# A change to a kernel

A Trainium2 kernel in raw Bass. Each change is traced through the code before it is run; then its result is given, and at the end why.

## The inputs

From the reference program:

~~~python
D_MODEL = 1024
BATCH = 1
SEQ = 512
DEPTH = 2
DEC_BATCH = 1
DEC_SEQ = 64
PAST_LEN = 1024
CHUNK = 64
N_AB = (DEPTH + 1) // 2
N_S5 = DEPTH // 2
LRU_WIDTH = D_MODEL // 2
LRU_HEADS = 8
LRU_HEAD_DIM = LRU_WIDTH // LRU_HEADS
CONV_WIDTH = 4
RG_C = 8.0
HG_WIDTH = D_MODEL // 2
HG_HEADS = 4
HG_DK = HG_WIDTH // HG_HEADS
HG_DV = HG_WIDTH // HG_HEADS
HG_BLOCK = 16
RMS_EPS = 1e-6
S5_WIDTH = D_MODEL
S5_GROUP = 16
S5_GROUPS = S5_WIDTH // S5_GROUP
S5_STATE = 64
N_EXPERTS = 16
N_EXPERT_GROUPS = 4
EXPERTS_PER_GROUP = N_EXPERTS // N_EXPERT_GROUPS
TOP_K = 2
D_EXPERT = 512
ALPHA = (2.0 * DEPTH) ** 0.25
BETA = (8.0 * DEPTH) ** -0.25
LN_EPS = 1e-5
D_IN_AB = 2 * LRU_WIDTH + 4 * HG_WIDTH
AB_SPLITS = [LRU_WIDTH, 2 * LRU_WIDTH, 2 * LRU_WIDTH + HG_WIDTH,
             2 * LRU_WIDTH + 2 * HG_WIDTH, 2 * LRU_WIDTH + 3 * HG_WIDTH]
kernel_name = 'hybrid_rglru_hgrn2_s5_moe_stream_step'
F32 = jnp.float32
~~~

## The kernel

This version passes the check below. Parts that the changes do not touch are left out, as marked.

~~~python
import concourse.bass as bass
from concourse import mybir
from contextlib import ExitStack
F32 = mybir.dt.float32
F32R = mybir.dt.float32r
I32 = mybir.dt.int32
U32 = mybir.dt.uint32
ALU = mybir.AluOpType
ACT = mybir.ActivationFunctionType
AX_X = mybir.AxisListType.X
P = 128
D = 1024
KT = D // P
T_PROMPT, T_SAMPLE = 512, 64
T = T_PROMPT + T_SAMPLE
TT = 120
TILES = [(t, min(TT, T - t)) for t in range(0, T, TT)]
NT = len(TILES)
HALF = T // 2
# ... lines 20 to 29 left out
QUAD = 4 * BLK
NQ = T // QUAD
NQ_P = T_PROMPT // QUAD
# ... lines 33 to 39 left out
CAP = 96
# ... lines 41 to 43 left out
CHUNK = 4096
SB0 = 16512
RAW_AT = [SB0, SB0 + 16384]
SPL_AT = [SB0 + 32768, SB0 + 65536]
FT_AT = SB0 + 98304
YT_AT = FT_AT + 2 * KT * T * 4
XTOK_AT = YT_AT + 2 * KT * T * 4
TEMP_AT = XTOK_AT + NT * D * 4
SB_END = 229344
def stream_kernel(nc, a, o):
    with ExitStack() as ctx:
        taken = [TEMP_AT]
        def at(name, shape, offset, dt=F32):
            return nc.alloc_sbuf_tensor_at(name, shape, dt, offset=offset)
# ... lines 58 to 67 left out
        ps = ctx.enter_context(nc.psum_tensor("ps", [P, 8, 512], F32))
        raw = [at(f"raw{i}", [P, CHUNK], RAW_AT[i]) for i in range(2)]
# ... lines 70 to 73 left out
        yt_hi = at("yt_hi", [P, KT, T], YT_AT, F32R)
        yt_lo = at("yt_lo", [P, KT, T], YT_AT + 4 * KT * T, F32R)
        xtok = at("xtok", [P, NT, D], XTOK_AT)
        ident = small("ident", P)
# ... lines 78 to 198 left out
        xg = nc.dram_tensor("xg", (ROUNDS_MAX * SLOTS, D), F32, kind="Internal").ap()
        yg = nc.dram_tensor("yg", (ROUNDS_MAX * SLOTS, D), F32, kind="Internal").ap()
        S = {}
        def s(name):
            if name not in S:
                S[name] = sem(name)
            return S[name]
# ... lines 206 to 217 left out
        count = [0, 0]
# ... lines 219 to 247 left out
        def ln_stats(dve, link, tag, i, x=None):
            v, n = nc.vector, TILES[i][1]
            st, mv = lnst[0:n, i % 2], lnmv[0:n, i % 2]
# ... lines 251 to 476 left out
        def experts_sp(sp_, l, table=None):
# ... lines 478 to 481 left out
            def fetch(home, q, e):
                src = w3[q][:, e:e + 1] if isinstance(e, int) else w3[q][:, bass.ds(e, 1)]
                src = src.rearrange("p e k n -> p (e k) n")
                sp_.dma_start(raw[home][:].rearrange("p (k n) -> p k n", k=src.shape[1]), src
                              ).then_inc(s(f"ld{home}" + L), 16)
            def up_weights(q, e):
                sp_.wait_ge(s(f"lo{q}" + L), e)
                fetch(q, q, e)
            def down_weights(e, odd=None):
                if not (isinstance(e, int) and e < 2):
# ... lines 492 to 498 stand in the diff
            sp_.wait_ge(*mixed[l])
            if table:
                sp_.wait_ge(s("s5_par"), PAR_TAB)
            down_weights(0)
# ... lines 503 to 509 left out
            with nc.Fori(2, E // 2, engines=[sp_.engine], hint_back_edge=True) as pair:
                for odd in range(2):
                    down_weights(2 * pair - 1 + odd, 1 - odd)
                    up_weights(0, 2 * pair + odd)
# ... lines 514 to 522 left out
        def experts_pool(pool, l):
            L = f"_{l}"
            def load_x(it):
                pool.wait_ge(s("p_xt" + L), it)
                rows = xg[bass.ds(it * CAP, CAP)] if not isinstance(it, int) else xg[it * CAP:it * CAP + CAP]
                pool.dma_start(xe[0:CAP, :], rows).then_inc(s("xe" + L), 16)
            def store_y(it):
                pool.wait_ge(s("y_ev" + L), it + 1)
                rows = yg[bass.ds((it + 1) * CAP - CAP, CAP)] if not isinstance(it, int) else yg[it * CAP:it * CAP + CAP]
# ... lines 532 to 547 left out
        def experts_act(act, l, early=None):
            L, sa = f"_{l}", nc.scalar
            def hi(q, it, done, landed=16, pair=None, odd=None):
                home = down_home(it, odd) if q == 2 else q
                if q == 2 and pair is None and isinstance(it, int):
                    pair = it // 2
# ... lines 554 to 872 left out
        def store_tokens(sp_, tag):
            yp, ys = o["y_prompt"][0], o["y_sample"][0]
            for i, (t0, n) in enumerate(TILES):
# ... lines 876 to 881 left out
                for r, m, rows in parts:
                    sp_.dma_start(rows, xtok[r:r + m, i, :]).then_inc(s("res_landed"), 16)
            sp_.wait_ge(s("res_landed"), 32 * (NT + 1))
        G, SP_, GC, CL = 64, 64, 16, 8
        NC_P, NC_S = T_PROMPT // CL, T_SAMPLE // CL
        NCH = NC_P + NC_S
        PAIRS = G // 2
        ar0 = SB0
        LEVELS = 2
        S_AT = NC_P + 2 ** LEVELS
        SLOTS_Z = S_AT + NC_S + 1
# ... lines 893 to 919 stand in the diff
        ox = at("s5_o", [P, 2, CL + 1, PAIRS, GC], FT_AT)
        q_at = [FT_AT]
        def early(name, shape, parts=P, dt=F32):
            n = 4
            for c in shape:
                n *= c
            x = at(name, [P] + shape, q_at[0], dt)
            q_at[0] += -(-n // 32) * 32
            assert q_at[0] <= YT_AT, name
# ... lines 929 to 934 left out
        pw = early("s5_pw", [2, CL + 1, PAIRS])
# ... lines 936 to 947 left out
        x_d = nc.dram_tensor("x_d", (SPILLED * P, D), F32, kind="Internal").ap()
# ... lines 949 to 956 left out
        w_tmp0_at = taken[0]
        w_tmp0 = small("s5_wtmp0", QT * CL * GC)
        bb_at = taken[0]
        N_BB = 2 * PAIRS * GC
        bb_pr = at("s5_bbpr", [P, N_BB + 2 * CL * PAIRS], bb_at)
        bb = bb_pr[:, 0:N_BB].rearrange("p (r a c) -> p r a c", r=2, c=GC)
        pr_ = bb_pr[:, N_BB:N_BB + 2 * CL * PAIRS].rearrange("p (r s a) -> p r s a", r=2, a=PAIRS)
        taken[0] += 4 * N_BB
        bd_at = taken[0]
        bd = small("s5_bd", [2, PAIRS, 2 * GC])
        w_tmp = [w_tmp0, at("s5_wtmp1", [P, QT * CL * GC], bd_at + 4096)]
        s0dk = small("s5_s0dk", 3 * PAIRS)
        taken[0] = bd_at + 8192 + 512
        pole24 = small("s5_pole24", [LEVELS, 2, 2, PAIRS])
# ... lines 971 to 977 stand in the diff
        eye = at("s5_eye", [P, GC], DEYE_AT + 4 * PAIRS * GC)
        dk = at("s5_dk", [P, PAIRS], DEYE_AT + 4 * PAIRS * GC + 64)
        assert DEYE_AT + 4 * PAIRS * GC + 64 + 128 <= FT_AT
        poles = [pole1[:]] + [pole24[:, lv] for lv in range(LEVELS)]
        STF_AT = YT_AT + 8 * CHUNK - 2816
        stf = at("s5_stf", [P, 4, P], STF_AT)
        J_AT = STF_AT - 4864
# ... lines 985 to 1000 stand in the diff
                   wos[:, :, 512:D], wos[:, :, D + 512:2 * D]]
        def half_of(h_):
            return slice(CHUNK // 2 * h_, CHUNK // 2 * h_ + CHUNK // 2)
        def s5_split(c, h_):
            return 10 + 2 * c + h_ + 1
        def pairs_of(x):
# ... lines 1007 to 1015 stand in the diff
        def poles_in(sp_):
            sp_.wait_ge(s("z"), 24)
            for dst, src in ((q["are"], pairs_of(a["s5_a_re"][0])), (q["aim"], pairs_of(a["s5_a_im"][0])),
# ... lines 1019 to 1023 left out
                sp_.dma_start(dst, src).then_inc(s("s5_par"), 16)
        def table_out(sp_):
            sp_.wait_ge(s("prep"), 3)
            sp_.dma_start(tab_d, tab[:]).then_inc(s("s5_par"), 16)
        def s5_sp(sp_):
            def load(c):
                if c >= 2:
                    sp_.wait_ge(s("lo_done"), s5_split(3 if c == 5 else 1, 1))
                r_ = raw_slot[c]
                sp_.dma_start(raw_of[c][:].rearrange("p (k n) -> p k n", n=512), chunks1[c]).then_inc(s(f"w_landed{r_}"), 16)
# ... lines 1034 to 1037 left out
            sp_.wait_ge(s("lo_done"), s5_split(1, 1))
            def c_rows(ri, nm):
                c_src = a[f"s5_c_{nm}"][0].rearrange("(q j b) c p -> q b j c p", b=2, j=8)
                for qq in range(4):
                    for b in range(2):
                        sp_.dma_start(craw[:, ri, qq, 64 * b:64 * b + 64], c_src[qq, b]).then_inc(s("s5_bc"), 16)
            def table(dst, first, last):
                sp_.dma_start(dst, tab_d[:, TAB[first].start:TAB[last].stop]).then_inc(s("s5_par"), 16)
            def u_store(m):
                sp_.wait_ge(s("ub"), KT + m + 1)
                sp_.dma_start(u_d[m], ub[:, m]).then_inc(s(f"u_out{u_batch(m) % 2}"), 16)
            def u_load(b):
                m0_, m1_ = U_BATCH[b]
                sp_.wait_ge(s(f"u_out{b % 2}"), 16 * (m1_ - m0_) + (16 * U_BATCH[0][1] if b == 2 else 0))
                rows = u_d.rearrange("m (g c) s n -> s c (m g) n", c=GC)
                for st in range(CL):
                    sp_.dma_start(ut[GC * st:GC * st + GC, 8 * m0_:8 * m1_, :], rows[st, :, 8 * m0_:8 * m1_]
                                  ).then_inc(s(f"ut{b}"), 16)
            sp_.wait_ge(s("ub"), 1)
# ... lines 1057 to 1063 stand in the diff
            for i in range(SPILLED):
# ... lines 1065 to 1098 stand in the diff
        def pairs_half(half):
            return slice(PAIRS // 2 * half, PAIRS // 2 * half + PAIRS // 2)
        def o_turn(t):
            pairs, r_ = slice(QT * (t // 2), QT * (t // 2) + QT), t % 2
            shape = [P, CL, QT, GC]
            c_of = lambda table: table[:, r_, pairs].rearrange("p (x a) c -> p x a c", x=1).to_broadcast(shape)
            p_of = lambda part: pf[:, part, :, pairs].rearrange("p s (a x) -> p s a x", x=1).to_broadcast(shape)
            return ox[:, r_, 1:CL + 1, pairs], (c_of(ct), p_of(0)), (c_of(ctn), p_of(1))
        def w_done(t):
            first, last = [part for part in W_PARTS if part[0] <= t < part[1]][0]
            return 3 * first + (3 * (t - first) + 5 if t < last - 1 else 3 * (last - first))
        W_PARTS = ((0, 8),)
        W_ALL = w_done(7)
# ... lines 1112 to 1121 stand in the diff
            g2 = 2 * GC
            g.tensor_tensor(eye[0:g2, :], ident[0:g2, 0:GC], ident[0:g2, GC:g2], ALU.add).then_inc(s("s5_pool"), 1)
            pool.wait_ge(s("s5_pool"), 1)
            d_eye = d_eye_[0:g2]
            g.tensor_tensor(d_eye, dk[0:g2, :].rearrange("p (a x) -> p a x", x=1).to_broadcast([g2, PAIRS, GC]),
                            eye[0:g2, :].rearrange("p (x c) -> p x c", x=1).to_broadcast([g2, PAIRS, GC]),
                            ALU.mult).then_inc(s("s5_pool"), 1)
            pool.wait_ge(s("x_done"), 16)
            g.memset(mm_[:, G // 2:G], 0.0).then_inc(s("m_zero"), 1)
            for half in range(2):
                pool.wait_ge(s("s5_pool"), 2 + half)
                pool.wait_ge(s("s5_drain"), 16 + 4 * half + 4)
# ... lines 1134 to 1145 stand in the diff
            act.wait_ge(s(f"w_landed{raw_slot[c]}"), count[raw_slot[c]] + 16 * (c // 2 + 1))
            if c == 4:
                act.wait_ge(s("lo_done"), s5_split(2, 1))
            if c == 5:
                act.wait_ge(s("y"), Y_U + NT)
            for h_ in range(2):
                sa.activation(whi_s5[split_slot[c]][:, half_of(h_)], raw_of[c][:, half_of(h_)],
                              ACT.Copy).then_inc(s("hi_done"), 1)
        def poles_act(act):
            sa = nc.scalar
            act.wait_ge(s("s5d"), 1)
            sa.activation(qdt[:, 1, :], qdt[:, 0, :], ACT.Tanh, scale=0.5).then_inc(s("s5a"), 1)
            act.wait_ge(s("s5d"), 2)
            sa.activation(q["t"], q["x"], ACT.Tanh, scale=0.5).then_inc(s("s5a"), 1)
            act.wait_ge(s("s5d"), 3)
            sa.activation(q["sn"], q["r"], ACT.Sin).then_inc(s("s5a"), 1)
            sa.activation(q["sh"], q["r"], ACT.Sin, scale=0.5).then_inc(s("s5a"), 1)
        def poles_out_of_psum(act):
            sa = nc.scalar
            act.wait_ge(s("s5_pt"), 1)
            sa.activation(tab[:, TAB["s0"]], ps[:, 7, 4 * PAIRS:6 * PAIRS], ACT.Copy)
            sa.activation(tab[0:2 * GC, TAB["dk"]], ps[0:2 * GC, 7, 6 * PAIRS:7 * PAIRS], ACT.Copy)
            sa.activation(t4[:].rearrange("p a b -> p (a b)"), ps[:, 7, 0:4 * PAIRS], ACT.Copy).then_inc(s("s5a"), 1)
        def s5_act(act):
            sa = nc.scalar
            hi = lambda c: s5_hi(act, c)
            def x_hi(i):
                t0, n = TILES[i]
                for hf_ in range(2):
                    act.wait_ge(s("xt"), 2 * NT + 2 * i + hf_ + 1)
                    sa.activation(ft_hi[:, 4 * hf_:4 * hf_ + 4, t0:t0 + n],
                                  ps[:, 4 + 2 * (i % 2) + hf_, :].rearrange("p (k t) -> p k t", t=P)[:, :, 0:n],
                                  ACT.Copy).then_inc(s("xt_hi"), 1)
            hi(1)
            def u_out(i):
                half, m = i // KT, i % KT
# ... lines 1182 to 1189 stand in the diff
                x_hi(i)
            combine_act(act, 0, behind_norm)
            for i in range(5, N_U - 1):
                u_out(i)
            act.wait_ge(s("s5_par"), PAR_OUT)
            act.wait_ge(s("s5_pt"), 2)
            for part, at_, sign in ((0, ct[:, 0], 1.0), (1, ct[:, 1], -1.0), (1, ctn[:, 0], -1.0), (0, ctn[:, 1], -1.0)):
                ins = sa.activation(at_.rearrange("p a b -> p (a b)"), ps[:, 5 + part, :], ACT.Copy, scale=sign)
            ins.then_inc(s("s5a"), 1)
            u_out(N_U - 1)
            act.wait_ge(s("y"), Y_U)
            act.wait_ge(s("s5_par"), PAR_A)
            sa.activation(dk[:], s0dk[:, 2 * PAIRS:3 * PAIRS], ACT.Copy)
            sa.activation(zst[:, S_AT].rearrange("p a b -> p (a b)"), s0_in, ACT.Copy).then_inc(s("s5a"), 1)
            act.wait_ge(s("s5a"), 6)
            sa.activation(ox[:, :, 0], ct[:], ACT.Copy).then_inc(s("s5a"), 1)
            def w_out_of_psum(quarter):
                for t in (2 * quarter, 2 * quarter + 1):
                    for h_ in range(2):
                        i = 2 * t + h_
                        act.wait_ge(s("s5_fill"), i + 1)
                        p0 = QT * quarter + 4 * h_
                        sa.activation(wl[:, t % 2, p0:p0 + 4, :].rearrange("p a b -> p (a b)"), ps[:, 3 + i % 2, :],
                                      ACT.Copy).then_inc(s("s5_drain"), 1)
            def x_in(quarter):
# ... lines 1215 to 1223 stand in the diff
            for quarter in range(4):
                if quarter < 3:
                    w_out_of_psum(quarter + 1)
                x_in(quarter)
            act.wait_ge(s("bd"), 1)
            for b in range(2):
                r_ = slice(64 * b, 64 * b + 64)
                sa.activation(bd[r_, :, :, GC * b:GC * b + GC], bb[r_], ACT.Copy).then_inc(s("bd"), 1)
            act.wait_ge(s("x_done"), 16)
            sa.activation(mm_[:, 0:G // 2], ident[:].rearrange("p (x c) -> p x c", x=1).to_broadcast([P, G // 2, P]),
                          ACT.Copy, scale=0.0).then_inc(s("m_zero"), 1)
            for i in range(8):
# ... lines 1236 to 1280 stand in the diff
                for i, (t0, n) in enumerate(TILES):
                    j = NT * ph + i
                    if ph and i >= 2:
                        x1t_copy(act, 1, i - 1)
# ... lines 1285 to 1287 left out
                    sa.activation(sg[j % 2][0:n, :], ps[0:n, 2 * (j % 2) + 1, :], ACT.Sigmoid).then_inc(s("sg"), 1)
                    if ph and i == 1:
                        x1t_copy(act, 1, 0)
                    if ph:
                        ln_act(act, "mix1", [i])
                if ph == 0:
                    hi(5)
        def s5_lo(dve, c):
            tt, k = nc.vector.tensor_tensor, split_slot[c]
            for h_ in range(2):
                dve.wait_ge(s("hi_done"), s5_split(c, h_))
                tt(wlo_s5[k][:, half_of(h_)], raw_of[c][:, half_of(h_)], whi_s5[k][:, half_of(h_)].bitcast(F32),
                   ALU.subtract).then_inc(s("lo_done"), 1)
        def poles_dve(dve, link):
            v = nc.vector
            tt, ts = v.tensor_tensor, v.tensor_scalar
            M, A_, S_ = ALU.mult, ALU.add, ALU.subtract
# ... lines 1305 to 1360 left out
        def inputs_dve(dve, link):
            v, tt, M, A_, S_ = nc.vector, nc.vector.tensor_tensor, ALU.mult, ALU.add, ALU.subtract
# ... lines 1363 to 1371 left out
        def powers_dve(dve, link):
            v, tt, M, A_, S_ = nc.vector, nc.vector.tensor_tensor, ALU.mult, ALU.add, ALU.subtract
# ... lines 1374 to 1390 left out
        def table_dve(dve, link):
            v, tt, ts = nc.vector, nc.vector.tensor_tensor, nc.vector.tensor_scalar
            M, A_, S_ = ALU.mult, ALU.add, ALU.subtract
# ... lines 1394 to 1414 left out
        def s5_dve(dve, link, split_lo):
# ... lines 1416 to 1431 left out
            M, A_, S_ = ALU.mult, ALU.add, ALU.subtract
            dve.wait_ge(s("s5_par"), PAR_A)
            def w_products(t):
                pairs, ri = slice(QT * (t // 2), QT * (t // 2) + QT), t % 2
                shape = [P, QT, CL, GC]
                b_r, b_i = (bb[:, r_, pairs].rearrange("p a (x c) -> p a x c", x=1).to_broadcast(shape) for r_ in range(2))
                p_of = lambda r_: pr_[:, r_, :, pairs].rearrange("p s (a x) -> p a s x", x=1).to_broadcast(shape)
# ... lines 1439 to 1443 left out
                tt(w_tmp[t % 2][:].rearrange("p (a s c) -> p a s c", a=QT, c=GC), b_i, p_of(1 - ri), M).then_inc(s("w_m"), 1)
            def w_sum(t):
                dve.wait_ge(s("w_m"), 3 * t + 2)
                tt(wt[t][:], wt[t][:], w_tmp[t % 2][:].rearrange("p (a s c) -> p a s c", a=QT, c=GC),
                   S_ if t % 2 == 0 else A_).then_inc(s("w_m"), 1)
# ... lines 1449 to 1457 left out
            def o_products(p):
                dst, first, second = o_place(p)
                tmp = o_half(p)
                if p == 0:
# ... lines 1462 to 1467 stand in the diff
                tt(tmp, *second, M).then_inc(s("o_c"), 1)
            def o_sum(p):
                dst, tmp = o_place(p)[0], o_half(p)
                dve.wait_ge(s("o_c"), o_done_no(p) - 1 - (p < O_TURNS - 1))
                tt(dst, dst, tmp, A_).then_inc(s("o_c"), 1)
            def o_half(p):
                return o_pair[p % 2].rearrange("p (s a c) -> p s a c", s=CL, c=GC)
            def o_turns(p0, p1):
# ... lines 1476 to 1479 left out
                if p1 == O_TURNS:
# ... lines 1481 to 1483 left out
            def join(lv, first, c):
                pairs, step = slice(QP * c, QP * c + QP), 2 << lv
# ... lines 1486 to 1502 left out
            for m in range(Z_STEPS):
# ... lines 1504 to 1506 left out
                if m:
                    dve.wait_ge(s("z_done"), m)
# ... lines 1509 to 1515 left out
                tt(z1, z1, tmp[:, :, :, 1], A_).then_inc(s("z_done"), 1)
            def between(c):
                dve.wait_ge(s("z_done"), Z_STEPS + c)
                for lv in reversed(range(LEVELS)):
                    ins = join(lv, 1 << lv, c)
                    if lv:
                        link(ins)
                ins.then_inc(s("z_done"), 1)
# ... lines 1524 to 1540 stand in the diff
            for ph in range(2):
                if ph:
                    lo(5)
                for i, (t0, n) in enumerate(TILES):
                    j = NT * ph + i
                    dve.wait_ge(s("sg"), j + 1)
                    x = xtok[0:n, i, 512 * ph:512 * ph + 512]
# ... lines 1548 to 1551 left out
                    if ph:
                        dve.wait_ge(s("mix1_glu"), 2 * j + 2)
                        ln_dve(dve, link, "mix1", i)
        def poles_turned(pe):
# ... lines 1556 to 1559 left out
            te.transpose(ps[0:2 * GC, 7, 6 * PAIRS:7 * PAIRS], qd, ident[0:PAIRS, 0:PAIRS]).then_inc(s("s5_pt"), 1)
        def s5_pe(pe, mm3):
# ... lines 1562 to 1572 left out
            def u_product(i):
                half, m = i // KT, i % KT
                tk, cols = slice(HALF * half, HALF * half + HALF), slice(P * (m % 4), P * (m % 4) + P)
# ... lines 1576 to 1578 left out
                if i >= 4:
                    pe.wait_ge(s("ub"), i - 3)
                pe.wait_ge(s("x_split"), NT + (3 if half == 0 else NT))
                for k in range(KT):
                    if half == 0 and m % 4 == 0 and k in (0, KT // 2):
                        pe.wait_ge(s("lo_done"), s5_split(m // 4, k // (KT // 2)))
# ... lines 1585 to 1593 stand in the diff
                    wl_ = wlo_s5[slots[half]][:].rearrange("p (k n) -> p k n", n=512)
                    for k in range(KT):
                        if k in (0, KT // 2):
# ... lines 1597 to 1603 stand in the diff
                u_product(i)
                if i in (2, 4):
                    x_transpose(3 + (i == 4))
                if i == N_U - 4:
                    pe.wait_ge(s("x_split"), 2 * NT)
                    pe.wait_ge(s("s5_bc"), 16 * 16)
                    for ri in range(2):
                        for qq in range(4):
                            ins = te.transpose(ps[:, 5 + ri, P * qq:P * qq + P], craw[:, ri, qq, :], ident[:])
                    ins.then_inc(s("s5_pt"), 1)
            pe.wait_ge(s("ub"), N_U)
            pe.wait_ge(s("s5a"), 6)
            def w_transposes(quarter):
                for t in (2 * quarter, 2 * quarter + 1):
                    pe.wait_ge(s("w_m"), w_done(t))
                    for i in (2 * t, 2 * t + 1):
                        if i >= 2:
                            pe.wait_ge(s("s5_drain"), i - 1)
                        for j in range(4):
                            ins = te.transpose(ps[:, 3 + i % 2, P * j:P * j + P],
                                               wt[t][:, 4 * (i % 2) + j].rearrange("p a b -> p (a b)"), ident[:])
                        ins.then_inc(s("s5_fill"), 1)
            def x_products(quarter):
                pe.wait_ge(s("s5_drain"), 4 * quarter + 4)
                pe.wait_ge(s(f"ut{u_batch(2 * quarter + 1)}"), 16 * CL)
                for i in range(4 * quarter, 4 * quarter + 4):
                    if i >= 2:
                        pe.wait_ge(s("x_in"), i - 1)
                    for ri in range(2):
# ... lines 1633 to 1640 stand in the diff
            for quarter in range(4):
                if quarter < 3:
                    w_transposes(quarter + 1)
                x_products(quarter)
            pe.wait_ge(s("bd"), 3)
            for i in range(8):
                if i % 2 == 0:
                    pe.wait_ge(s("o_c"), o_done_no(O_ORDER.index(i + 1)))
                    pe.wait_ge(s("s5a"), 8)
                if i >= 2:
                    pe.wait_ge(s("s5_drain"), 16 + i - 1)
                for j in range(4):
                    pair = 4 * i + j
                    for ri in range(2):
# ... lines 1655 to 1703 stand in the diff
        @block.sync
        def _(sp_):
            def load_half(h_):
                ks = slice(KT // 2 * h_, KT // 2 * h_ + KT // 2)
                sp_.dma_start(raw[0][:].rearrange("p (k n) -> p k n", n=512)[:, ks], chunks0[0][0][0][:, ks]
                              ).then_inc(s("w_half" if h_ == 0 else "w_landed0"), 16)
            def load_chunk(c):
                if c >= 2:
                    sp_.wait_ge(s("lo_done"), split_no(c - 2))
                for src, col, n in chunks0[c]:
                    dst = raw[c % 2][:].rearrange("p (k n) -> p k n", n=512)[:, :, col:col + n]
                    sp_.dma_start(dst, src).then_inc(s(f"w_landed{c % 2}"), 16)
            for i, (t0, n) in enumerate(TILES):
                for r, m, rows in x_rows(t0, n):
                    sp_.dma_start(xin[i][r:r + m, :], rows).then_inc(s(f"x_landed{x_group[i]}"), 16)
# ... lines 1719 to 1817 left out
        def _(act):
# ... lines 1819 to 1906 left out
            def head_input(h, m):
                zi = 8 + 4 * h + m
                dst, fn = ((hf, ACT.Sigmoid), (hq, ACT.Copy), (hv, ACT.Copy), (hg, ACT.Silu))[m]
# ... lines 1910 to 1974 left out
        def _(dve):
# ... lines 1976 to 2098 left out
            def band(b):
                lo_ = 4 * NQ * (b + 1)
                rows = dfac[:, lo_:lo_ + (4 * NQ + 1) * (4 - b)].rearrange("p (i x) -> p i x", x=4 * NQ + 1)
# ... lines 2102 to 2134 left out
            def next_state(h, q):
# ... lines 2136 to 2139 left out
                dst = srn[:, q, :] if q < NQ_P else s_end[:]
# ... lines 2141 to 2148 left out
            def head_end(h):
                r_, o_, g_ = hr[h % 2], ho[h % 2], hg[h % 2]
# ... lines 2151 to 2201 left out
        def _(pe):
# ... lines 2203 to 2267 left out
            for h in range(HEADS):
# ... lines 2269 to 2288 left out
                def scores(q):
                    r0, c0 = QUAD * (q % 2), QUAD * (q // 2)
# ... lines 2291 to 2295 left out
                def increment(q):
                    rows = slice(QUAD * (q % 2), QUAD * (q % 2) + QUAD)
# ... lines 2298 to 2309 left out
                def outputs(q):
                    rows = slice(QUAD * (q % 2), QUAD * (q % 2) + QUAD)
                    out = ps[:, 4 + q % 2, QUAD * (q // 2):QUAD * (q // 2) + QUAD]
                    if q:
                        if q < NQ_P:
                            pe.wait_ge(s("state"), NQ * h + q)
                        else:
                            pe.wait_ge(s("st_in"), 16 * (h + 1))
                        te.matmul(out, srn[:, q - 1, :] if q < NQ_P else s_in[:],
                                  ha_q[:, QUAD * q:QUAD * q + QUAD], start=True, stop=False)
                    return te.matmul(out, vtok[rows, q // 2, :], sc[rows, q // 2, :], start=(q == 0), stop=True)
# ... lines 2321 to 2374 left out
    arrays, ins, outs = {}, {}, {}
# ... lines 2376 to 2378 left out
        ins[name] = nc.dram_tensor(f"in_{name}", value.shape, mybir.dt.from_np(value.dtype), kind="ExternalInput").ap()
# ... lines 2380 to 2384 left out
~~~

## The check

Each version is built for the chip and then run in the instruction-level simulator with its race detector on. The run must end, and the outputs must be finite and agree with the reference within bounds. A version can fail by a data race, a semaphore race, a deadlock, NaN or inf, wrong values, a read of memory that it has not written, or a refusal by the build. The simulator fills memory that was never written with NaN and refuses most reads of bytes that still belong to an earlier tile.

## Change 1, to the kernel above

~~~diff
--- before.py
+++ after.py
@@ -492,7 +492,7 @@
                     sp_.wait_ge(s("lo2" + L), e - 1)
                 fetch(down_home(e, odd), 2, e)
             for q in range(2):
-                sp_.wait_ge(s("lo_done"), (9 + q, 20 + 2 * q)[l])
+                sp_.wait_ge(s("lo_done"), (9 + q, 22)[l])
                 fetch(q, q, 0)
             if table:
                 table(sp_)
@@ -893,27 +893,28 @@
         UT_AT = SB0
         Z_AT = SPL_AT[0]
         QP = 8
-        SPAD_N = 4 * 2 * QP * 2 * NCH
-        HOLE_AT = UT_AT + G * NCH * 4
-        SPAD_AT = [Z_AT + SLOTS_Z * 2 * PAIRS * 4, HOLE_AT]
-        W_AT = SPAD_AT[0] + SPAD_N
+        NCZ = S_AT + NC_S
+        chunk_cols = ((0, NC_P, 0), (NC_P, NCH, S_AT - NC_P))
+        HOLE_AT = UT_AT + G * NCZ * 4
+        YRAW_N = 4 * 2 * CL * NCH
+        YRAW_AT = [Z_AT + SLOTS_Z * 2 * PAIRS * 4, HOLE_AT]
+        W_AT = YRAW_AT[0] + 2 * YRAW_N
         END_AT = W_AT + PAIRS * 2 * P * 4
-        PF_AT = RAW_AT[1] + 4 * CHUNK - 2048
         ub_at = YT_AT + 8192
-        Y2_AT = ub_at + G * NCH * 4
+        Y2_AT = ub_at + G * NCZ * 4
         zst = at("s5_z", [P, SLOTS_Z, 2, PAIRS], Z_AT)
-        ut = at("s5_ut", [P, G, NCH], UT_AT)
-        spad = [at(f"s5_spad{i}", [P, 2, QP, 2, NCH], SPAD_AT[i]) for i in range(2)]
+        ut = at("s5_ut", [P, G, NCZ], UT_AT)
+        yraw = [at(f"s5_yraw{i}", [P, 2, CL, NCH], YRAW_AT[i // 2] + YRAW_N * (i % 2)) for i in range(4)]
         QT = PAIRS // 4
-        SPILLED = 4
+        SPILLED = NT
         x_home = [XTOK_AT + 4 * D * k for k in range(SPILLED)]
         w_at = [YT_AT, YT_AT + 4096, Y2_AT, Y2_AT + 4096, HOLE_AT, HOLE_AT + 4096, HOLE_AT + 8192, x_home[0]]
         wt = [at(f"s5_wt{i}", [P, QT, CL, GC], x_at) for i, x_at in enumerate(w_at)]
-        assert HOLE_AT + 12288 <= PF_AT and SPAD_AT[1] + SPAD_N <= PF_AT and Y2_AT + 8192 + 512 <= XTOK_AT
+        assert HOLE_AT + 12288 <= SPL_AT[0] and Y2_AT + 8192 + 512 <= XTOK_AT
         wl = at("s5_w", [P, 2, PAIRS, P], W_AT)
         mm_ = at("s5_m", [P, G, P], W_AT)
         craw = at("s5_craw", [P, 2, 4, P], x_home[3])
-        ub = at("s5_u", [P, KT, CL, NCH], ub_at)
+        ub = at("s5_u", [P, KT, CL, NCZ], ub_at)
         ct = at("s5_ct", [P, 2, PAIRS, GC], x_home[1])
         ctn = at("s5_ctn", [P, 2, PAIRS, GC], x_home[2])
         ksb = at("s5_k", [P, PAIRS, P], YT_AT)
@@ -971,7 +972,7 @@
         s0_in = s0dk[:, 0:2 * PAIRS]
         o_tmp = at("s5_otmp", [P, CL, QT, GC], x_home[3])
         o_tmp2 = at("s5_otmp2", [P, CL * QT * GC], w_tmp0_at)
-        pf = at("s5_pf", [P, 2, CL, PAIRS], PF_AT)
+        pf = at("s5_pf", [P, 2, CL, PAIRS], x_home[4])
         pole1 = at("s5_pole1", [P, 2, 2, PAIRS], Y2_AT + 8192)
         DEYE_AT = END_AT
         d_eye_ = at("s5_deye", [P, PAIRS, GC], DEYE_AT)
@@ -985,16 +986,17 @@
         sctmp = at("s5_tmp", [P, 2, 2, 2, PAIRS], J_AT)
         jtmp = at("s5_jtmp", [P, 2, SLOTS_Z // 2, 2, QP], J_AT)
         assert J_AT + 4 * 2 * (SLOTS_Z // 2) * 2 * QP <= STF_AT and STF_AT + 2048 <= YT_AT + 8 * CHUNK
-        ych = [at(f"s5_y{i}", [P, CL, P], x_at) for i, x_at in enumerate((w_tmp0_at, w_tmp0_at + 4 * CL * P))]
+        ych = [at(f"s5_y{i}", [P, 2, 8, NCH], w_tmp0_at + 8 * 8 * NCH * i) for i in range(3)]
+        assert w_tmp0_at + 24 * 8 * NCH <= bd_at + 8192
         sg = [at(f"sg{i}", [P, 512], FT_AT + 8 * CHUNK + 2048 * i) for i in range(2)]
         whi_s5 = [whi[0], whi[1], at("whi3", [P, CHUNK], FT_AT, F32R)]
         wlo_s5 = [wlo[0], wlo[1], at("wlo3", [P, CHUNK], FT_AT + 4 * CHUNK, F32R)]
         split_slot = [1, 0, 1, 2, 0, 1]
-        raw_slot = [1, 0, 0, 1, 0, 1]
-        raw_z = at("raw_z", [P, CHUNK], Z_AT)
-        raw_of = [raw[1], raw[0], raw_z, raw[1], raw[0], raw[1]]
-        assert 4 * CHUNK <= SPAD_AT[0] - Z_AT
-        u_d = nc.dram_tensor("u_d", (KT, P, CL, NCH), F32, kind="Internal").ap()
+        raw_slot = [1, 0, 1, 0, 1, 0]
+        raw_x = at("raw_x", [P, CHUNK], XTOK_AT)
+        raw_of = [raw[1], raw[0], raw_x, raw[0], raw[1], raw[0]]
+        u_d = nc.dram_tensor("u_d", (KT, P, CL, NCZ), F32, kind="Internal").ap()
+        y_d = nc.dram_tensor("y_d", (KT, P, CL, NCH), F32, kind="Internal").ap()
         wis = a["w_in_s5"][0].rearrange("(k p) n -> p k n", p=P)
         wos = a["w_out_s5"][0].rearrange("(k p) n -> p k n", p=P)
         chunks1 = [wis[:, :, 0:512], wis[:, :, 512:D], wos[:, :, 0:512], wos[:, :, D:D + 512],
@@ -1007,9 +1009,10 @@
             return x.rearrange("(a b) p -> a (b p)", b=2)
         PAR_IN = 16 * 8
         PAR_TAB = PAR_IN + 16
-        PAR_A = PAR_TAB + 16 * 5
+        PAR_A = PAR_TAB + 16 * 4
         PAR_OUT = PAR_A + 16 * SPILLED
-        PAR_BACK = PAR_OUT + 16 * SPILLED
+        PAR_PF = PAR_OUT + 16
+        PAR_BACK = PAR_PF + 16 * SPILLED
         U_BATCH = ((0, 4), (4, 6), (6, 8))
         def u_batch(m):
             return [b for b, (m0_, m1_) in enumerate(U_BATCH) if m0_ <= m < m1_][0]
@@ -1057,7 +1060,6 @@
             table(bb_pr[:], "bb", "pr")
             table(pole24[:].rearrange("p l k r a -> p (l k r a)"), "pole24", "pole24")
             table(s0dk[:], "s0", "dk")
-            table(pf[:].rearrange("p r s a -> p (r s a)"), "pf", "pf")
             sp_.wait_ge(s("ln_x"), 2 * NT)
             table(pole1[:].rearrange("p k r a -> p (k r a)"), "pole1", "pole1")
             sp_.wait_ge(s("s5_par"), PAR_A)
@@ -1065,34 +1067,53 @@
                 sp_.dma_start(x_d[P * i:P * i + TILES[i][1]], xtok[0:TILES[i][1], i, :]).then_inc(s("s5_par"), 16)
             sp_.wait_ge(s("s5_par"), PAR_OUT)
             sp_.wait_ge(s("x_split"), 2 * NT)
+            table(pf[:].rearrange("p r s a -> p (r s a)"), "pf", "pf")
             c_rows(0, "re")
             c_rows(1, "im")
+            sp_.wait_ge(s("m_zero"), 1)
             for m in range(KT):
                 u_store(m)
                 if m == 5:
                     u_load(0)
             u_load(1)
             u_load(2)
-            sp_.wait_ge(s("s5_fill"), 16)
-            sp_.wait_ge(s("o_c"), 2 * O_TURNS)
-            sp_.wait_ge(s("s5a"), 8)
-            for i in range(SPILLED):
-                sp_.dma_start(xtok[0:TILES[i][1], i, :], x_d[P * i:P * i + TILES[i][1]]).then_inc(s("s5_par"), 16)
-            sp_.wait_ge(s("m_zero"), 2)
+            sp_.wait_ge(s("m_zero"), 3)
             for half in range(2):
                 sp_.wait_ge(s("s5_pool"), 3 + half)
                 for st in range(CL):
                     for b in range(2):
                         sp_.dma_start(mm_[GC * st:GC * st + GC, PAIRS * half + b:PAIRS * (half + 1):2, GC * st:P],
                                       ksb[GC * b:GC * b + GC, pairs_half(half), 0:P - GC * st]).then_inc(s(f"s5_m{half}"), 16)
-            sp_.wait_ge(s("stf"), 1)
+            sp_.wait_ge(s("s5_fill"), 16)
+            sp_.wait_ge(s("o_c"), 2 * O_TURNS)
+            sp_.wait_ge(s("s5a"), 8)
+            load(2)
+            sp_.wait_ge(s("s5a"), 9)
             for i, nm in enumerate(("p_s5_re", "p_s5_im", "s_s5_re", "s_s5_im")):
                 sp_.dma_start(pairs_of(o[nm][0, 0]), stf[0:PAIRS, i, :]).then_inc(s("s5_bc"), 16)
-            sp_.wait_ge(s("spad"), PAIRS // QP)
-            load(2)
+            def y_store(b):
+                sp_.wait_ge(s("y_gelu"), 2 * b + 2)
+                rows = y_d[2 * b:2 * b + 2].rearrange("m (g c) s n -> s c (m g) n", c=GC)
+                for st in range(CL):
+                    sp_.dma_start(rows[st], ych[b % 3][GC * st:GC * st + GC].rearrange("p m g n -> p (m g) n")
+                                  ).then_inc(s(f"y_out{b % 2}"), 16)
+            def y_load(b):
+                sp_.wait_ge(s(f"y_out{b % 2}"), 16 * CL * (b // 2 + 1))
+                if b:
+                    sp_.wait_ge(s("yt_raw"), 16 * b)
+                sp_.dma_start(yraw[b][:].rearrange("p m s n -> p m (s n)"),
+                              y_d[2 * b:2 * b + 2].rearrange("m p s n -> p m (s n)")).then_inc(s("yt_raw"), 16)
+            y_store(0)
+            for b in range(1, 4):
+                y_store(b)
+                y_load(b - 1)
+            y_load(3)
             sp_.wait_ge(s("y_mm"), 8)
             load(3)
-            sp_.wait_ge(s("w_landed0"), count[0] + 32)
+            sp_.wait_ge(s("lo_done"), s5_split(2, 1))
+            for i in range(SPILLED):
+                sp_.dma_start(xtok[0:TILES[i][1], i, :], x_d[P * i:P * i + TILES[i][1]]).then_inc(s("s5_par"), 16)
+            sp_.wait_ge(s("ytl_s5"), 8)
             load(4)
             load(5)
             sp_.wait_ge(s("s5_bc"), 16 * 16 + 64)
@@ -1112,10 +1133,16 @@
         Z_STEPS = NC_P >> LEVELS
         O_ORDER = (0, 2, 4, 6, 1, 3, 5, 7)
         O_TURNS = 8
+        def y_bank(i):
+            return 2 * ((i + 1) % 4)
+        def y_banks(i):
+            return ps[:, y_bank(i):y_bank(i) + 2, 0:4 * NCZ].rearrange("p b (g n) -> p b g n", n=NCZ)
         def o_done_no(t):
             return 2 * t + 3 if t < O_TURNS - 1 else 2 * O_TURNS
         def s5_pool(pool):
             g = nc.gpsimd
+            pool.wait_ge(s("comb"), 4)
+            g.memset(ub[:, :, :, NC_P:S_AT], 0.0).then_inc(s("m_zero"), 1)
             pool.wait_ge(s("w_m"), W_ALL)
             g.memset(bd[:], 0.0).then_inc(s("bd"), 1)
             pool.wait_ge(s("s5a"), 7)
@@ -1134,12 +1161,10 @@
                 pairs = pairs_half(half)
                 g.tensor_tensor(ksb[0:g2, pairs, 0:GC], ksb[0:g2, pairs, 0:GC], d_eye[:, pairs], ALU.add
                                 ).then_inc(s("s5_pool"), 1)
-            pool.wait_ge(s("o_c"), 2 * O_TURNS)
-            for i in range(2):
-                g.memset(spad[i][:], 0.0).then_inc(s("s5_pool"), 1)
             ln_gains_after(pool)
         def ln_gains_after(pool):
-            pool.wait_ge(s("yt_s5"), 8)
+            for i in range(2):
+                pool.wait_ge(s(f"y_out{i}"), 32 * CL)
             ln_gains_pool(pool, "mix1")
         def s5_hi(act, c):
             sa = nc.scalar
@@ -1182,8 +1207,13 @@
                 act.wait_ge(s("y"), NT + i + 1)
                 act.wait_ge(s("comb"), 4 if m == KT - 1 else 3)
                 n2 = HALF // CL
-                sa.activation(ub[:, m, :, n2 * half:n2 * half + n2],
-                              ps[:, i % 4, 0:HALF].rearrange("p (n s) -> p s n", s=CL), ACT.Copy).then_inc(s("ub"), 1)
+                for n0, n1, gap in chunk_cols:
+                    n0, n1 = max(n0, n2 * half), min(n1, n2 * half + n2)
+                    if n0 < n1:
+                        ins = sa.activation(ub[:, m, :, n0 + gap:n1 + gap],
+                                            ps[:, i % 4, 0:HALF].rearrange("p (n s) -> p s n", s=CL)[:, :, n0 - n2 * half:n1 - n2 * half],
+                                            ACT.Copy)
+                ins.then_inc(s("ub"), 1)
             def behind_norm(i):
                 for j in {3: (0, 1, 2), 4: (3, 4)}.get(i, ()):
                     u_out(j)
@@ -1215,9 +1245,10 @@
                 for i in range(4 * quarter, 4 * quarter + 4):
                     act.wait_ge(s("x_done"), i + 1)
                     for ri in range(2):
-                        for sl, n0, n1 in ((1, 0, NC_P), (S_AT - NC_P + 1, NC_P, NCH)):
-                            ins = sa.activation(zst[:, n0 + sl:n1 + sl, ri, 2 * i:2 * i + 2],
-                                                ps[:, 5 + i % 2, 0:4 * NCH].rearrange("p (r a n) -> p r n a", r=2, a=2)[:, ri, n0:n1],
+                        for n0, n1, gap in chunk_cols:
+                            n0, n1 = n0 + gap, n1 + gap
+                            ins = sa.activation(zst[:, n0 + 1:n1 + 1, ri, 2 * i:2 * i + 2],
+                                                ps[:, 5 + i % 2, 0:4 * NCZ].rearrange("p (r a n) -> p r n a", r=2, a=2)[:, ri, n0:n1],
                                                 ACT.Copy)
                     ins.then_inc(s("x_in"), 1)
             w_out_of_psum(0)
@@ -1236,45 +1267,31 @@
                 act.wait_ge(s("s5_fill"), 16 + i + 1)
                 sa.activation(ksb[0:2 * GC, 4 * i:4 * i + 4, :].rearrange("p a b -> p (a b)"), ps[0:2 * GC, 3 + i % 2, :],
                               ACT.Copy).then_inc(s("s5_drain"), 1)
-            act.wait_ge(s("s5_pool"), 6)
             act.wait_ge(s("s5_pt"), 3)
-            sa.activation(stf[0:PAIRS].rearrange("p a b -> p (a b)"), ps[0:PAIRS, 0, :], ACT.Copy).then_inc(s("stf"), 1)
-            def pad_states(c):
-                act.wait_ge(s("z_done"), Z_STEPS + c + 1)
-                if c >= 2:
-                    act.wait_ge(s("y_mm"), 2 * (c - 1))
-                for b in range(2):
-                    r_ = slice(64 * b, 64 * b + 64)
-                    for n0, n1, sl in ((0, NC_P, 0), (NC_P, NCH, S_AT - NC_P)):
-                        ins = sa.activation(spad[c % 2][r_, :, :, b, n0:n1],
-                                            zst[r_, n0 + sl:n1 + sl, :, QP * c:QP * c + QP].rearrange("p n r a -> p r a n"),
-                                            ACT.Copy)
-                ins.then_inc(s("spad"), 1)
+            sa.activation(stf[0:PAIRS].rearrange("p a b -> p (a b)"), ps[0:PAIRS, 0, :], ACT.Copy).then_inc(s("s5a"), 1)
             def y_gelu(i):
                 act.wait_ge(s("y_mm"), i + 1)
-                if i >= 2:
-                    act.wait_ge(s("yt_s5"), i - 1)
-                for hb_ in range(2):
-                    ins = sa.activation(ych[i % 2][0:NCH, :, 64 * hb_:64 * hb_ + 64].rearrange("n t (g c) -> n g t c", c=GC),
-                                        ps[0:NCH, 2 * (i % 2) + hb_, :].rearrange("n (g t c) -> n g t c", g=4, c=GC),
-                                        ACT.Gelu_apprx_tanh)
+                if i == 6:
+                    act.wait_ge(s("y_out0"), 16 * CL)
+                for n0, n1, gap in chunk_cols:
+                    ins = sa.activation(ych[(i // 2) % 3][:, i % 2, :, n0:n1].rearrange("p (b g) n -> p b g n", b=2),
+                                        y_banks(i)[:, :, :, n0 + gap:n1 + gap], ACT.Gelu_apprx_tanh)
                 ins.then_inc(s("y_gelu"), 1)
             def y_hi(i):
-                act.wait_ge(s("yt_s5"), i + 1)
-                for hb_ in range(2):
-                    ins = sa.activation(yt_hi[:, i, :].rearrange("p (n t) -> p t n", t=CL)[:, 4 * hb_:4 * hb_ + 4, :],
-                                        ps[:, 4 + 2 * (i % 2) + hb_, 0:4 * NCH].rearrange("p (t n) -> p t n", n=NCH), ACT.Copy)
-                ins.then_inc(s("yth_s5"), 1)
-            pad_states(0)
-            pad_states(1)
-            for i in range(8):
+                act.wait_ge(s("yt_raw"), 16 * (i // 2) + 16)
+                sa.activation(yt_hi[:, i, :].rearrange("p (n t) -> p t n", t=CL), yraw[i // 2][:, i % 2], ACT.Copy
+                              ).then_inc(s("yth_s5"), 1)
+            for i in range(6):
                 y_gelu(i)
-                if i in (1, 3):
-                    pad_states(2 + i // 2)
-                if i:
-                    y_hi(i - 1)
-            y_hi(7)
+            y_hi(0)
+            y_hi(1)
+            y_gelu(6)
+            y_gelu(7)
+            y_hi(2)
+            y_hi(3)
             hi(2)
+            for i in range(4, 8):
+                y_hi(i)
             hi(3)
             hi(4)
             for ph in range(2):
@@ -1462,6 +1479,7 @@
                     dve.wait_ge(s("s5a"), 6)
                     dve.wait_ge(s("y"), Y_U)
                     dve.wait_ge(s("w_m"), W_ALL)
+                    dve.wait_ge(s("s5_par"), PAR_PF)
                 if p >= 2:
                     dve.wait_ge(s("o_c"), o_done_no(p - 2))
                 tt(dst, *first, M)
@@ -1524,17 +1542,17 @@
             between(0)
             between(1)
             between(2)
+            between(3)
+            def y_lo(i):
+                dve.wait_ge(s("yth_s5"), i + 1)
+                tt(yt_lo[:, i, :].rearrange("p (n t) -> p t n", t=CL), yraw[i // 2][:, i % 2],
+                   yt_hi[:, i, :].bitcast(F32).rearrange("p (n t) -> p t n", t=CL), S_).then_inc(s("ytl_s5"), 1)
             dve.wait_ge(s("s5_bc"), 16 * 16 + 64)
-            for i in range(8):
-                dve.wait_ge(s("yth_s5"), i + 1)
-                for hb_ in range(2):
-                    dst = yt_lo[:, i, :].rearrange("p (n t) -> p t n", t=CL)[:, 4 * hb_:4 * hb_ + 4, :]
-                    ins = tt(dst, ps[:, 4 + 2 * (i % 2) + hb_, 0:4 * NCH].rearrange("p (t n) -> p t n", n=NCH),
-                             yt_hi[:, i, :].bitcast(F32).rearrange("p (n t) -> p t n", t=CL)[:, 4 * hb_:4 * hb_ + 4, :], S_)
-                ins.then_inc(s("ytl_s5"), 1)
-                if i == 0:
-                    between(3)
+            for i in range(4):
+                y_lo(i)
             lo(2)
+            for i in range(4, 8):
+                y_lo(i)
             lo(3)
             lo(4)
             dve.wait_ge(s("s5_par"), PAR_BACK)
@@ -1585,9 +1603,9 @@
                     ins = mm3(ps[:, i % 4, 0:HALF], whc[:, k, cols], wlc[:, k, cols],
                               ft_hi[:, k, tk], ft_lo[:, k, tk], k == 0, k == KT - 1)
                 ins.then_inc(s("y"), 1)
-            def token_major(i, j, slots, first_chunk, route=False):
+            def token_major(i, j, slots, first_chunk, route=False, halves_=(0, 1)):
                 t0, n = TILES[i]
-                for half in range(2):
+                for half in halves_:
                     if half and route:
                         route_between(pe, 1, i)
                     wh = whi_s5[slots[half]][:].rearrange("p (k n) -> p k n", n=512)
@@ -1597,7 +1615,8 @@
                             pe.wait_ge(s("lo_done"), s5_split(first_chunk + half, k // (KT // 2)))
                         ins = mm3(ps[0:n, 2 * (j % 2) + half, :], yt_hi[:, k, t0:t0 + n], yt_lo[:, k, t0:t0 + n],
                                   wh[:, k, :], wl_[:, k, :], k == 0, k == KT - 1)
-                ins.then_inc(s("y"), 1)
+                if 1 in halves_:
+                    ins.then_inc(s("y"), 1)
             for i in range(3):
                 x_transpose(i)
             for i in range(N_U):
@@ -1633,8 +1652,8 @@
                         for j in range(2):
                             for b in range(2):
                                 pair = 2 * i + j
-                                c0 = (2 * ri + j) * NCH
-                                ins = te.matmul(ps[64 * b:64 * b + 64, 5 + i % 2, c0:c0 + NCH],
+                                c0 = (2 * ri + j) * NCZ
+                                ins = te.matmul(ps[64 * b:64 * b + 64, 5 + i % 2, c0:c0 + NCZ],
                                                 wl[:, ri, pair, 64 * b:64 * b + 64], ut[:, 2 * pair + b, :], start=True, stop=True)
                     ins.then_inc(s("x_done"), 1)
             w_transposes(0)
@@ -1655,49 +1674,53 @@
                         ins = te.matmul(ps[0:2 * GC, 3 + i % 2, P * j:P * j + P], bd[:, ri, pair, :],
                                         ox[:, ri, 0:CL, pair, :], start=(ri == 0), stop=(ri == 1))
                 ins.then_inc(s("s5_fill"), 1)
+            def y_out_of(i, j):
+                return ps[:, y_bank(i) + j // 4, NCZ * (j % 4):NCZ * (j % 4) + NCZ]
+            def chunk_products(i):
+                if i % 4 == 0:
+                    pe.wait_ge(s(f"s5_m{i // 4}"), 16 * 16)
+                if i >= 4:
+                    pe.wait_ge(s("y_gelu"), i - 3)
+                for j in range(8):
+                    te.matmul(y_out_of(i, j), mm_[:, 8 * i + j, :], ut[:, 8 * i + j, :], start=True, stop=False)
+            def state_products(i):
+                pe.wait_ge(s("z_done"), Z_STEPS + i // 2 + 1)
+                for j in range(4):
+                    pair = 4 * i + j
+                    for ri in range(2):
+                        for b in range(2):
+                            r_ = slice(64 * b, 64 * b + 64)
+                            ins = te.matmul(y_out_of(i, 2 * j + b), ox[r_, ri, 1:CL + 1, pair, :], zst[r_, 0:NCZ, ri, pair],
+                                            start=False, stop=(ri == 1))
+                ins.then_inc(s("y_mm"), 1)
+            pe.wait_ge(s("o_c"), 2 * O_TURNS)
+            pe.wait_ge(s("s5_drain"), 16 + 8)
+            pe.wait_ge(s("x_in"), 16)
+            for i in range(3):
+                chunk_products(i)
             pe.wait_ge(s("z_done"), Z_STEPS)
             for i, (sl, ri) in enumerate(((NC_P, 0), (NC_P, 1), (S_AT + NC_S, 0), (S_AT + NC_S, 1))):
                 ins = te.transpose(ps[0:PAIRS, 0, P * i:P * i + P], zst[:, sl, ri, :], ident[:])
             ins.then_inc(s("s5_pt"), 1)
-            pe.wait_ge(s("o_c"), 2 * O_TURNS)
-            pe.wait_ge(s("stf"), 1)
-            pe.wait_ge(s("s5_drain"), 16 + 8)
-            pe.wait_ge(s("x_in"), 16)
-            def outputs(i):
-                if i % 4 == 0:
-                    pe.wait_ge(s(f"s5_m{i // 4}"), 16 * 16)
-                pe.wait_ge(s("spad"), i // 2 + 1)
-                if i >= 2:
-                    pe.wait_ge(s("y_gelu"), i - 1)
-                for j in range(8):
-                    g_ = 8 * i + j
-                    pair, b = g_ // 2, g_ % 2
-                    out = ps[0:NCH, 2 * (i % 2) + j // 4, P * (j % 4):P * (j % 4) + P]
-                    te.matmul(out, ut[:, g_, :], mm_[:, g_, :], start=True, stop=False)
-                    for ri in range(2):
-                        ins = te.matmul(out, spad[(i // 2) % 2][:, ri, pair % QP, b, :], ox[:, ri, 1:CL + 1, pair, :],
-                                        start=False, stop=(ri == 1))
-                ins.then_inc(s("y_mm"), 1)
-            def outputs_t(i):
-                pe.wait_ge(s("y_gelu"), i + 1)
-                if i >= 2:
-                    pe.wait_ge(s("ytl_s5"), i - 1)
-                for st in range(CL):
-                    ins = te.transpose(ps[:, 4 + 2 * (i % 2) + st // 4, NCH * (st % 4):NCH * (st % 4) + NCH],
-                                       ych[i % 2][0:NCH, st, :], ident[0:NCH, 0:NCH])
-                ins.then_inc(s("yt_s5"), 1)
-            for i in range(8):
-                outputs(i)
-                if i:
-                    outputs_t(i - 1)
-            outputs_t(7)
+            state_products(0)
+            state_products(1)
+            pe.wait_ge(s("s5a"), 9)
+            chunk_products(3)
+            state_products(2)
+            state_products(3)
+            for i in range(4, 8):
+                chunk_products(i)
+                state_products(i)
             pe.wait_ge(s("ytl_s5"), 8)
             for ph in range(2):
                 for i in range(NT):
                     j = NT * ph + i
                     if j >= 2:
                         pe.wait_ge(s("mix1_glu"), 2 * j - 2)
-                    token_major(i, j, ((1, 2), (0, 1))[ph], 2 + 2 * ph, route=ph == 1)
+                    if j == 0:
+                        token_major(0, 0, (1, 2), 2, halves_=(0,))
+                        token_major(1, 1, (1, 2), 2, halves_=(0,))
+                    token_major(i, j, ((1, 2), (0, 1))[ph], 2 + 2 * ph, route=ph == 1, halves_=(1,) if j < 2 else (0, 1))
                     if ph:
                         route_early(pe, 1, i)
         block = ctx.enter_context(nc.Block())
~~~

### Trace

1. Hunks in order.
 - `experts_sp`: the `lo_done` threshold is 22 for both q when l=1.
 - Layout: `NCZ` = 68+8 = 76. `ut`, `ub` and `u_d` get 76 columns, `spad` becomes four `yraw`, and HOLE_AT and Y2_AT move. SPILLED becomes 5.
 - `pf` moves to `x_home[4]`. `ych` becomes three channel-major tiles.
 - `raw_slot`, `raw_of` and `raw_x` change, and `y_d` is new. PAR_A drops one table and PAR_PF is new.
 - `s5_sp`: `pf` loads late, a `m_zero` wait is added, and `y_store`/`y_load` and a new load order appear.
 - Pool: the gap of `ub` is zeroed and the `spad` memsets go.
 - ACT: `u_out` skips the gap, `x_in` uses NCZ, and `pad_states` is gone. `y_gelu` and `y_hi` are rewritten.
 - DVE: PAR_PF wait and `y_lo`.
 - PE: `token_major` gets `halves_`. `outputs`/`outputs_t` become `chunk_products`/`state_products` over banks `2*((i+1)%4)`.

2. Does raw reuse in the experts hold? `s5_split(5,1)` = 10+10+1+1 = 22, and c=5 now uses raw[0]. Waiting 22 covers both.

3. Layout in bytes from SB0.
 - `ut` ends at 19456 = HOLE. wt4..6 end at 31744, within 32768.
 - `zst` is 77·64·4 = 19712, from 32768 to 52480. yraw0/1 end at 61696 = W_AT, and END is 94464. d_eye, eye and dk end at 96704, below 98304.
 - From YT: `ub` is 8192..27648, wt2/3 reach 35840, and pole1 ends at 36352, below 36864.
 - `ych` takes 3·4608 = 13824 of 16384.
 - The asserts hold.

4. Does `ych` overwrite live data? It covers w_tmp0/o_tmp2, bb and bd. `y_gelu(0)` waits `y_mm` 1. PE reached that after `o_c` 16 and after its own bd matmuls, and matmuls complete in program order per the Trainium skill's TensorE page. Closed.

5. Load counts. c=2 waits `w_landed1` at count+32, c=3 `w_landed0` at +32, c=4 `w_landed1` at +48, and c=5 `w_landed0` at +48. `load(4)` follows `lo_done` of c=2, and `load(5)` follows `s5_split(3,1)`. No two transfers in flight share a slot semaphore. `load(4)` into raw[1] would cover yraw2/3, but it follows `sp_.wait_ge(s("ytl_s5"), 8)`. Closed.

6. `raw_x` covers xtok rows 0..3, which hold wt7, ct, ctn and craw/o_tmp. `load(2)` follows `s5_fill` 16, `o_c` 16 and `s5a` 8. The x return follows `s5_split(2,1)`. `pf` in `x_home[4]` loads after PAR_OUT and is read after PAR_PF. Closed.

7. Deadlock check.
 - SP issues the mm_ copies after `m_zero` 3 (pool gap, pool half, ACT half) and `s5_pool` 3 and 4, none of which needs the new y path.
 - PE runs chunk_products(0..2), then the transpose to bank 0 (`s5_pt` 3). ACT writes `s5a` 9, and PE then goes on to chunk 3 in banks 0,1.
 - ACT runs gelu 0..5, then y_hi(0) on `yt_raw` 16, from `y_load(0)` after `y_store(1)`, which needs `y_gelu` 4.
 - `y_gelu(6)` needs `y_out0` 128, given by store 0. Chunk 6 needs `y_gelu` 3.
 - No cycle.

8. `y_out` and `yt_raw`. The order is store 0, 1, load 0, store 2, load 1, store 3, load 2, load 3. `y_load(0)` waits `y_out0` 128 before store 2 adds to it, and each load waits `yt_raw` 16·b. Each wait has one set of increments. Closed.

9. Do `y_hi` writes hit ksb? y_hi(0) and y_hi(1) write YT 0..4608, inside ksb half 0. Its copies have landed through `s5_m0`, `y_mm`, gelu, store and load. y_hi(2) and y_hi(3) reach 9216, inside half 1, but follow `y_gelu(7)` and so `s5_m1`. `y_lo` waits for the stf stores. Closed.

10. Gap slots 65..67 of `zst` are now read by `zst[r_, 0:NCZ, ri, pair]`. Their writer is in lines left out, so nothing is claimed. Each moving column makes only its own output column, and gelu skips the gap ranges.

11. Banks. i=0 uses 2,3; i=1 uses 4,5; i=2 uses 6,7; i=3 uses 0,1. i=4 returns to 2,3 after `y_gelu` 1. Columns run to 4·76 = 304. PE waits `s5_drain` 24 and `x_in` 16 before using 3..6. No collision is found.

12. Do the accumulation flags survive the split into two functions?
 - chunk_products(0) runs `te.matmul(y_out_of(i, j), mm_[...], ut[...], start=True, stop=False)` for j=0..7. In bank 2, j=0 writes columns 0..75 and sets those written bits. j=1 has `start=True` in the same bank and all four quadrants.
 - The PSUM page of the Trainium skill says a first-flag matmul clears the bits of the whole 2 KiB bank over the quadrants it writes, leaving data alone. So j=1 clears the bits of 0..75 and sets 76..151. j=2 clears those, then j=3 clears again and sets only 228..303.
 - Bank 3 ends likewise, with only j=7's columns set.

13. state_products(0) follows. For pair 0, b=0, ri=0, the target is y_out_of(0, 0), bank 2 columns 0..75, with `start=False`. The bit is clear, so the product overwrites the mm_·ut term. ri=1 then finds the bit set and adds. Columns 0..75 end with the state term alone. The same holds for j=1 and j=2. At j=3 the bit is still set and both terms add. In bank 3, j=4, 5 and 6 lose their term and j=7 keeps it.

14. Could anything restore the bits? Between the two functions for i=0 come chunk_products(1) and (2), in banks 4..7, and the transposes in bank 0. None touches bank 2 or 3, and ACT and DVE writes never change the bits. For i=4..7 the calls are adjacent, with the same effect.
 The removed `outputs(i)` finished each group's three matmuls before the next start, so a later clear did no harm.

15. Size of the error: 48 of 64 groups lose the within-chunk response and the direct d term (`d_eye` is added into ksb, hence into mm_). The values stay finite, pass gelu, and feed the output projection, the norm and the experts. That exceeds any rounding bound.

16. Ranking: the lost partial sums occur on every schedule, since PE order is fixed. No race, cycle or overflow was found ahead of them. The gap columns are the lesser open point. The forecast is finite but wrong values.

Verdict before the run: it gives wrong values (chance of passing: 4 in 100).

### Result

The version was refused by the build.

~~~text
AssertionError: matmul: the stationary operand (lhsT) lowers to [[9216, 64], [512, 8], [1, 16]], which must be a [K, M] pattern with exactly one free dimension (got 3 dims including the partition dim); slice or rearrange lhsT so its free dims merge (the compiler back end: "RHS AP can only have one free dimension")
  line 2224, in stream_kernel: @block.tensor
  line 2382, in _: s5_pe(pe, mm3)
  line 1705, in s5_pe: state_products(0)
  line 1693, in state_products: ins = te.matmul(y_out_of(i, 2 * j + b), ox[r_, ri, 1:CL + 1, pair, :], zst[r_, 0:NCZ, ri, pair],
~~~

## Trying a fix

The build refuses the `lhsT` of `state_products`. `ox` is `[P, 2, CL + 1, PAIRS, GC]`, so one row is 9216 elements and one step `PAIRS * GC` = 512: `1:CL + 1` gives `[512, 8]`, `GC` gives `[1, 16]`. Before the change this slice was the moving operand. Storing steps within each pair supplies one run of 128 elements; a view keeps the other uses.
Two faults wait in the same products. Steps 12 and 13 name the flags; the first group in each bank alone should start. Also `b` alternates row tiles 0:64 and 64:128, while `j // 4` sends both to one bank, which the PSUM page of the Trainium skill forbids at the same time. Choosing the bank by `b` separates them; the gelu output must follow that order.

~~~diff
--- before.py
+++ after.py
@@ -919,5 +919,6 @@
         ctn = at("s5_ctn", [P, 2, PAIRS, GC], x_home[2])
         ksb = at("s5_k", [P, PAIRS, P], YT_AT)
-        ox = at("s5_o", [P, 2, CL + 1, PAIRS, GC], FT_AT)
+        ox_pair = at("s5_o", [P, 2, PAIRS, (CL + 1) * GC], FT_AT)
+        ox = ox_pair[:].rearrange("p r a (s c) -> p r s a c", c=GC)
         q_at = [FT_AT]
         def early(name, shape, parts=P, dt=F32):
@@ -1275,5 +1276,5 @@
                     act.wait_ge(s("y_out0"), 16 * CL)
                 for n0, n1, gap in chunk_cols:
-                    ins = sa.activation(ych[(i // 2) % 3][:, i % 2, :, n0:n1].rearrange("p (b g) n -> p b g n", b=2),
+                    ins = sa.activation(ych[(i // 2) % 3][:, i % 2, :, n0:n1].rearrange("p (g b) n -> p b g n", b=2),
                                         y_banks(i)[:, :, :, n0 + gap:n1 + gap], ACT.Gelu_apprx_tanh)
                 ins.then_inc(s("y_gelu"), 1)
@@ -1676,5 +1677,5 @@
                 ins.then_inc(s("s5_fill"), 1)
             def y_out_of(i, j):
-                return ps[:, y_bank(i) + j // 4, NCZ * (j % 4):NCZ * (j % 4) + NCZ]
+                return ps[:, y_bank(i) + j % 2, NCZ * (j // 2):NCZ * (j // 2) + NCZ]
             def chunk_products(i):
                 if i % 4 == 0:
@@ -1683,5 +1684,5 @@
                     pe.wait_ge(s("y_gelu"), i - 3)
                 for j in range(8):
-                    te.matmul(y_out_of(i, j), mm_[:, 8 * i + j, :], ut[:, 8 * i + j, :], start=True, stop=False)
+                    te.matmul(y_out_of(i, j), mm_[:, 8 * i + j, :], ut[:, 8 * i + j, :], start=(j < 2), stop=False)
             def state_products(i):
                 pe.wait_ge(s("z_done"), Z_STEPS + i // 2 + 1)
@@ -1691,5 +1692,5 @@
                         for b in range(2):
                             r_ = slice(64 * b, 64 * b + 64)
-                            ins = te.matmul(y_out_of(i, 2 * j + b), ox[r_, ri, 1:CL + 1, pair, :], zst[r_, 0:NCZ, ri, pair],
+                            ins = te.matmul(y_out_of(i, 2 * j + b), ox_pair[r_, ri, pair, GC:(CL + 1) * GC], zst[r_, 0:NCZ, ri, pair],
                                             start=False, stop=(ri == 1))
                 ins.then_inc(s("y_mm"), 1)
~~~

The stationary slice is now one free dim of 128, in the step and channel order of `mm_`. `ox` keeps its 36864 bytes and its index order. In each bank one start clears the bits, the other three groups overwrite, and the state terms add. New risks are the three free dims that the `ox` writers now need, and the left-out `o_place`. The gap slots of `zst` and the new load order stay untried, so a hidden fault may still show. Chance of passing: 66 in 100.

The patched version stopped with an error in the simulator.

~~~text
RuntimeError: I-7818: start=False matmul into ps outside an open accumulation group in that PSUM bank (none started, already stopped, or the data belongs to another group): missing start=True?
~~~

### A second try, on top of the first

The shape refusal is gone, but the first try's flag cure fell short. `I-7818` is cut and names no line. The printed products that now lack a proper group are the split ones: `start=(j < 2)` opens each bank once; groups `j` of 2 and above add without a start of their own, and the first `stop=(ri == 1)` closes the bank's group before the next pair adds with `start=False`. A start on every group would bring back steps 12 and 13. With a start of its own, each group has to run start, state terms and stop before its bank's next start, as the removed `outputs` did. One stop per bank would leave seven chunk products without their own start, so closing each group is surer. Only the early issue of chunk products is given up; the channel-major outputs and unpadded states stay.

~~~diff
--- before.py
+++ after.py
@@ -1678,18 +1678,16 @@
             def y_out_of(i, j):
                 return ps[:, y_bank(i) + j % 2, NCZ * (j // 2):NCZ * (j // 2) + NCZ]
-            def chunk_products(i):
+            def y_products(i):
                 if i % 4 == 0:
                     pe.wait_ge(s(f"s5_m{i // 4}"), 16 * 16)
                 if i >= 4:
                     pe.wait_ge(s("y_gelu"), i - 3)
-                for j in range(8):
-                    te.matmul(y_out_of(i, j), mm_[:, 8 * i + j, :], ut[:, 8 * i + j, :], start=(j < 2), stop=False)
-            def state_products(i):
                 pe.wait_ge(s("z_done"), Z_STEPS + i // 2 + 1)
                 for j in range(4):
                     pair = 4 * i + j
-                    for ri in range(2):
-                        for b in range(2):
-                            r_ = slice(64 * b, 64 * b + 64)
+                    for b in range(2):
+                        r_, g_ = slice(64 * b, 64 * b + 64), 2 * pair + b
+                        te.matmul(y_out_of(i, 2 * j + b), mm_[:, g_, :], ut[:, g_, :], start=True, stop=False)
+                        for ri in range(2):
                             ins = te.matmul(y_out_of(i, 2 * j + b), ox_pair[r_, ri, pair, GC:(CL + 1) * GC], zst[r_, 0:NCZ, ri, pair],
                                             start=False, stop=(ri == 1))
@@ -1698,19 +1696,12 @@
             pe.wait_ge(s("s5_drain"), 16 + 8)
             pe.wait_ge(s("x_in"), 16)
-            for i in range(3):
-                chunk_products(i)
             pe.wait_ge(s("z_done"), Z_STEPS)
             for i, (sl, ri) in enumerate(((NC_P, 0), (NC_P, 1), (S_AT + NC_S, 0), (S_AT + NC_S, 1))):
                 ins = te.transpose(ps[0:PAIRS, 0, P * i:P * i + P], zst[:, sl, ri, :], ident[:])
             ins.then_inc(s("s5_pt"), 1)
-            state_products(0)
-            state_products(1)
-            pe.wait_ge(s("s5a"), 9)
-            chunk_products(3)
-            state_products(2)
-            state_products(3)
-            for i in range(4, 8):
-                chunk_products(i)
-                state_products(i)
+            for i in range(8):
+                if i == 3:
+                    pe.wait_ge(s("s5a"), 9)
+                y_products(i)
             pe.wait_ge(s("ytl_s5"), 8)
             for ph in range(2):
~~~

Every group now runs start, two adds and stop before the next start in its bank, and the clear of a bank touches only finished sums. The two row halves still write different banks. The transposes in bank 0 wait for no product, and block 3 waits for `s5a` 9, so no cycle arises. What stays open is the gap slots of `zst` and the races behind the new transfers, which neither run has confirmed. Chance of passing: 71 in 100.

The patched version passed the check.

The run confirms that the refusal and `I-7818` are gone. It tests the bank split and gelu order only together, and not on a chip. The patch cures the faults with more order than needed: the chunk products of every block, which were issued before that block's own wait on `z_done` or, for blocks 0 to 2, before any, now come after it. "seven chunk products" is false: three per bank, six per block. "A start on every group" loses sums only while the products stay split.

## Why change 1 failed

The rule is the builder's, from its message: a stationary operand has exactly one free dim. Steps of 512 and 1 with counts of 8 and 16 do not merge. Before the change the stationary operand was a row of `spad`, whose columns form one run.

The second rule concerns accumulation. The simulator's error asks that a `start=False` matmul have a group still open in its bank, and a first-flag matmul clears the whole bank's bits on the quadrants it writes, by the PSUM page of the Trainium skill. The first try started only `j < 2` and stopped after every group, so the bank's group was likely closed before the next pair added its terms; the message names no line, so the run does not show which matmul was refused. By that page the last flag has no effect on the chip, and a matmul without the first flag overwrites where the bit is clear, so by the page the first try's flags would lose no sum there. The removed `outputs` finished each group before the next start. A single start per bank, with one stop at the bank's last matmul, also fits the page's rule for groups on disjoint columns.

On a chip. The build refuses this version, so no program exists and nothing reaches a chip.

The trace in hindsight. Step 13 reached the deciding line but discussed only its target columns and its accumulation flag; it never worked out the pattern of the `lhsT` operand. Step 1 recorded the replacement of `outputs` without noting that `ox` had moved from third argument to second.

Step 12's zero-region reading agrees with the PSUM page, but the unmodified flags of the failing version never ran, so its wrong sums are not shown by a run. Step 15's count of 48 groups follows from steps 12 and 13 only. Step 16 ranked that fault first and forecast finite but wrong values; that forecast was false, since a build refusal comes before any value.

The same page says that TensorE writes from different row tiles into one bank and quadrant can collide. In the failing version `y_out_of(i, 2 * j + b)` sends b=0 (partitions 0..63) and b=1 (partitions 64..127) to one bank back to back, so step 11's finding of no collision, repeated in step 16 as no race, missed this hazard. No run tested it. The patched version puts the two halves in different banks and runs each group from start to stop.

To carry over. When a rewrite exchanges the stationary and moving operands of a matmul, work out the step and count of each free dim of the new `lhsT` and check that they merge into one. When it also splits an accumulation, check start and stop bank by bank.
